# A change to a kernel

A Trainium2 kernel in raw Bass. Each change is traced through the code before it is run; then its result is given, and at the end why.

## The inputs

From the reference program:

~~~python
D_MODEL = 1024
BATCH = 1
SEQ = 512
DEPTH = 2
CHUNK = 64
N_MIXERS = 2
RWKV_HEAD = 64
RWKV_HEADS = D_MODEL // RWKV_HEAD
DECAY_LORA = 64
AAA_LORA = 64
MV_LORA = 32
GATE_LORA = 160
GN_EPS = 64e-5
CONV_WIDTH = 31
FFN_CONV_WIDTH = 3
D_FF = 2816
MEM_TOKENS = 256
XATTN_HEADS = 4
XATTN_HEAD_DIM = D_MODEL // XATTN_HEADS
NORM_EPS = 1e-6
LN_EPS = 1e-5
DEPTH_2 = 1
Q_BLOCK = 128
GLA_HEADS = 4
GLA_DK = 64
GLA_DV = 128
GLA_LOWRANK = 16
GLA_TAU = 16.0
FOX_HEADS = 8
FOX_HD = 64
CONV_W = 3
EPS = 1e-6
GLA_WIDTH = GLA_HEADS * GLA_DV
FOX_WIDTH = FOX_HEADS * FOX_HD
IN_SPLITS = (GLA_HEADS * GLA_DK, GLA_HEADS * GLA_DK, GLA_WIDTH, GLA_WIDTH, GLA_LOWRANK,
             FOX_WIDTH, FOX_WIDTH, FOX_WIDTH, FOX_HEADS, D_MODEL, D_MODEL)
IN_COLS = sum(IN_SPLITS)
IN_OFFSETS = tuple(int(v) for v in np.cumsum(IN_SPLITS)[:-1])
_drawn_inputs = setup_inputs
def setup_inputs(seed=0):
    out = dict(first_inputs(seed))
    for name, value in second_inputs(seed + 1).items():
        if name != "x":
            out[name + "_2"] = value
    return out
def setup_inputs(seed=0):
    import zlib
    import numpy as np
    out = dict(_drawn_inputs(seed))
    spreads = {}
    factors = {'mem_norm_g': 4.211,
     'norm_xattn_g': 6.365,
     'rwkv_w1': 2.908,
     'rwkv_w2': 2.832,
     'rwkv_ln_b': 3.326,
     'conv_b_in': 4.234,
     'conv_ln_b': 4.352,
     'conv_b_out': 2.736,
     'norm_mix_g_2': 3.566,
     'gla_alpha_b_2': 3.462,
     'gla_out_norm_g_2': 8.0,
     'fox_q_norm_g_2': 8.0,
     'fox_k_norm_g_2': 8.0,
     'gate_b_2': 3.801,
     'norm_ffn_g_2': 12.033,
     'conv_b_2': 16.646,
     'norm_final_g_2': 7.821}
    for name, (base, spread) in spreads.items():
        noise = np.random.default_rng([zlib.crc32(name.encode()), seed]).standard_normal(out[name].shape)
        drawn = base * np.exp(spread * noise) if base else spread * noise
        out[name] = __import__('jax').numpy.asarray(drawn.astype(out[name].dtype))
    for name, factor in factors.items():
        out[name] = (out[name] * factor).astype(out[name].dtype)
    return out
~~~

## The kernel

This version passes the check below. Parts that the changes do not touch are left out, as marked.

~~~python
from contextlib import ExitStack
import numpy as np
import concourse.bass as bass
from concourse import mybir
F32 = mybir.dt.float32
F32R = mybir.dt.float32r
ALU = mybir.AluOpType
ACT = mybir.ActivationFunctionType
AX = mybir.AxisListType
P = 128
D = 1024
KT = D // P
T = 512
MEM = 256
# ... lines 15 to 23 left out
ODD = 2
# ... lines 25 to 44 left out
MIXES = "kwagrv"
# ... lines 46 to 69 left out
    core = [(ss // 16 == tt // 16) & (ss < tt),
            (ss // 16 == tt // 16) & (tt < ss),
            (ss // 32 == tt // 32) & (ss // 16 != tt // 16) & (tt < ss),
            (ss // 32 != tt // 32) & (tt < ss),
            ss < tt, ss <= tt, ss == tt]
# ... lines 75 to 98 left out
class Chain:
    def __init__(self, eng, sem):
        self.eng, self.sem, self.base, self.n, self.at = eng, sem, 0, 0, None
# ... lines 102 to 104 left out
    def wait(self, back=0):
        v = self.base + self.n - back
        self.eng.wait_ge(self.sem, v if self.at is None else self.at + v)
    def enter(self, i, stride):
        self.base, self.n, self.at = self.base + self.n, 0, i * stride
    def leave(self, rounds, stride):
        assert self.n == stride, (self.n, stride)
        self.base, self.n, self.at = self.base + stride * rounds, 0, None
class Placed:
    def __init__(self, first, count, others):
        self.first, self.count, self.others = first, count, others
    def __getitem__(self, key):
        return (self.first if key[1] < self.count else self.others)[key]
class Plan:
    def __init__(self):
        self.total, self.first = {}, {}
# ... lines 121 to 129 left out
def build_program(nc, dram):
# ... lines 131 to 150 left out
            plan.take("kv1", tile=12)
            plan.take("kv1b", tile=4)
# ... lines 153 to 155 left out
            plan.take("kv0", tile=16)
# ... lines 157 to 179 left out
    with ctx:
        cursor = [2048]
        def size(shape):
            return 4 * int(np.prod(shape[1:]))
        def at(name, shape, dtype, offset):
            assert offset + size(shape) <= nc.sbuf_usable_end, (name, offset)
            return nc.alloc_sbuf_tensor_at(name, shape, dtype, offset=offset)
        def place(name, shape, dtype=F32):
            t = at(name, shape, dtype, cursor[0])
            cursor[0] += (size(shape) + 31) // 32 * 32
            return t
# ... lines 191 to 195 left out
        xt_at = cursor[0]
        xt = place("xt", [P, KT, T + 1])
        act_at = cursor[0]
        act_odd = place("act_odd", [P, KT, T], F32R)
        cursor[0] += 16384 + 256
        uph, upl = (at("up" + n, [P, KT, T], F32R, act_at + 160 + 16384 * j) for j, n in enumerate("hl"))
        acth, actl = Placed(act_odd, ODD, uph), upl
# ... lines 203 to 205 left out
        omu = at("omu", [P, 7 * KT], F32, 229120)
        tmp_at = cursor[0]
        tmp = place("tmp", [P, 2, T])
        sq_at = cursor[0]
        sq = place("sq", [P, 2, T])
        rstd_at = cursor[0]
        rstd = place("rstd", [P, T])
        zone = cursor[0]
# ... lines 214 to 221 left out
        cursor[0] = zone
        seqs = place("seqs", [P, 5, 16, 4, CH])
        seq = {n: seqs[:, j] for j, n in enumerate("wakrv")}
        v_at = cursor[0] - 16384
        yx_at = cursor[0]
        mixl = {0: place("mixl", [P, KT, T], F32R), 1: actl, 2: at("mixl_a", [P, KT, T], F32R, zone + 16384)}
        mixh = {0: at("mixh", [P, KT, T], F32R, v_at), 1: acth, 2: at("mixh_w", [P, KT, T], F32R, zone)}
        MIX_TO = {"k": 1, "w": 2, "a": 0, "g": 2, "r": 0, "v": 1}
        bsel = at("bsel", [P, 4, P], F32, rstd_at)
        gmidh = place("gmidh", [P, 2, T], F32R)
        gmidl = place("gmidl", [P, 2, T], F32R)
        mid_at = cursor[0]
        bonus = place("bonus", [8, 2, T])
        midh, midl = at("midh", [P, T], F32R, mid_at), at("midl", [P, T], F32R, mid_at + 2048)
        mid_all, gmid_all = at("mid_all", [P, T], F32, mid_at + 2048), at("gmid_all", [P, 2, T], F32, mid_at - 4096)
        plast = place("plast", [P, 16, 4])
        selk = place("selk", [P, 4, 8])
        kk, cs = (at("prep_" + n, [P, 4, T], F32, xt_at + 8192 * j) for j, n in enumerate(("kk", "cs")))
# ... lines 240 to 243 left out
        def core(name, shape):
            r = next(r for r in room if r[0] + size(shape) <= r[1])
            r[0] += size(shape)
            return at("core_" + name, shape, F32, r[0] - size(shape))
# ... lines 248 to 251 left out
        ND, AN0, CC, AT, TF, XX, UU, SS, VS = (both(n, 4) for n in ("nd", "an", "cc", "at", "tf", "x", "u", "s", "vs"))
        T1M, TBZ, WRE = both("t1m", 3, 4), both("tbz", 3, 4), both("wre", 4, 3)
        AN_NEXT, AN, BE, KTV, WA, WR, AK = (both(n, 2, 4) for n in ("an_next", "an12", "be", "ktv", "wa", "wr", "ak"))
        c_post = at("c_post", [P, 5, P], F32, yx_at)
        grs = at("grs", [P, KT, T], F32, zone + 16384)
        bselr = at("bselr", [8, 4, P], F32R, yx_at + 14336)
        bonus_h, bonus_l = (at("bonus_" + n, [8, 2, T], F32R, zone + 8192 + 4096 * j) for j, n in enumerate("hl"))
        cursor[0] = zone
        keys = place("keys", [P, KT, MEM])
        vals = place("vals", [P, KT, MEM])
# ... lines 262 to 270 stand in the diff
        assert cursor[0] == yx_at
        cursor[0] = yx_at + 2048
        meml = place("meml", [P, KT, MEM], F32R)
        meml_end = cursor[0]
        headh = Placed(at("head_odd", [P, KT, T], F32R, meml_end + 352), ODD,
                       at("headh", [P, KT, T], F32R, meml_end + 512))
        headl = at("headl", [P, KT, T], F32R, zone + 32768)
        cursor[0] = zone
        hidh, hidl = place("hidh", [P, FT, T], F32R), place("hidl", [P, FT, T], F32R)
        cu_at = cursor[0]
        cu = place("cu", [P, 4, T + 2])
        firsth, firstl = (at("first" + n, [P, KT, T], F32R, zone + 49504 + 16384 * j) for j, n in enumerate("hl"))
        assert act_at % 512 == 32 and zone % 512 == 192
        cg, cv, sg = (place("ffn_" + n, [P, 2, T]) for n in ("cg", "cv", "sg"))
        acc_y, acc_x = (at("acc_" + n, [P, T], F32, cu_at + 8256 + 2048 * j) for j, n in enumerate("yx"))
        cursor[0] = zone + 49152
        ub = place("ub", [P, KT, T])
        glu = place("glu", [P, KT, T])
        cursor[0] = meml_end
        gp = place("gp", [P, KT, T + CONVW - 1])
        diag = [place("diag1", [P, PETAPS, P])]
        cursor[0] = zone + 24576
        cursor[0] += 4096
        diag.insert(0, place("diag0", [P, PETAPS, P]))
        assert cursor[0] <= zone + 32768
        cursor[0] = zone
# ... lines 297 to 303 left out
        ket_at = cursor[0]
        ket = place("ket", [P, 4, 256])
        hyb_at = cursor[0]
# ... lines 307 to 310 left out
        assert cursor[0] <= 229120
        over = zone + 8192
        ls, le = at("ls", [P, 3, T], F32, over), at("le", [P, 3, T], F32, over + 6144)
        eb = at("eb", [P, 2, T], F32, over + 12288)
        enb = at("enb", [P, 2, T], F32, over + 6144)
        sct = at("sct", [P, 2, T], F32, over)
        states = at("gla_states", [P, NCH - 1, 2, P], F32, over + 4096)
        frs = at("frs", [P, 2, T], F32, over + 12288)
        fp = at("fox_p", [P, 2, 10 * P], F32, zone)
        fpt = at("fox_pt", [P, 2, 10 * P], F32, zone + 10240)
        yh, yl = at("yh", [P, KT, T], F32R, zone), at("yl", [P, KT, T], F32R, zone + 16384)
        gmask = hyb[:, T:T + P]
        hybr = at("hybr", [P, CONST_COLS["c_hybrid"]], F32R, hyb_at)
        ident_r, fmask_r = hybr[:, 0:P], hybr[:, T + P:T + 2 * P]
        cumh, cuml = (at("cum" + n, [P, T], F32R, ket_at + 2048 * j) for j, n in enumerate("hl"))
# ... lines 326 to 335 left out
        def key_square(j):
            return sq[:, j, :] if j < 2 else tmp[:, j - 2, :] if j < 4 else kk[:, j - 4, :]
# ... lines 338 to 349 left out
        val_ready, hi_ready, lo_ready = sem("val_ready"), sem("hi_ready"), sem("lo_ready")
# ... lines 351 to 361 left out
        mean_pe, var_pe, post_v, post_sq, post_ln, post_a, post_y, bonus_pe, bonus_split = (
            sem(n) for n in ("mean_pe", "var_pe", "post_v", "post_sq", "post_ln", "post_a", "post_y", "bonus_pe", "bonus_split"))
# ... lines 364 to 366 left out
        mem_in, mem_out, mem_back = sem("mem_in"), sem("mem_out"), sem("mem_back")
# ... lines 368 to 407 left out
        def _(sp):
            for j in range(4):
                sp.dma_start(xt[:, 2 * j:2 * j + 2, 1:T + 1], dram["x"][:, 2 * j:2 * j + 2, :]).then_inc(x_in[j], 16)
            sp.dma_start(common[:, :], dram["c_common"]).then_inc(common_in, 16)
            sp.dma_start(par[:, 0:NPAR], dram["par"]).then_inc(par_in, 16)
            with sp.Fori(0, UNITS // SLOTS) as i:
                for s in range(SLOTS):
                    sp.wait_ge(split_done, i * SLOTS + s + 1)
                    sp.dma_start(raw[:, s, :], dram["weights"][i * SLOTS + s]).then_inc(raw_in[s], 16)
            for k in (0, 2, 4, 6):
                sp.wait_ge(x_ready, plan("down2", "x") + SC + KT + k + 2)
                sp.dma_start(dram["out"][:, k:k + 2, 0:HALF], xt[:, k:k + 2, 1:HALF + 1]).then_inc(out_in, 16)
            for k in (2, 6):
                sp.wait_ge(x_ready, plan("down2", "x") + SC + 2 * KT + 1 + k + 2)
                sp.dma_start(dram["out"][:, k:k + 2, HALF:T], xt[:, k:k + 2, HALF + 1:T + 1]).then_inc(out_in, 16)
# ... lines 423 to 463 left out
        def _(pe):
# ... lines 465 to 482 left out
            def part(stage, k):
                pe.wait_ge(lo_ready, plan(stage, "split") + k + 1 + SC)
            def dense(stage, source, hi, lo, n=T, units=None, skip=0, also=None):
                u0, t0 = UNIT0[stage] + skip, plan(stage, "tile") + skip
                with pe.Fori(0, (units or dict(STREAM)[stage]) // SLOTS) as i:
                    for s in range(SLOTS):
                        split_unit(i * SLOTS + (u0 + s))
                        free_bank(i * SLOTS + (t0 + s))
                        for k in range(KT):
                            if s == 0:
                                part(source, k)
                            mm = product(bank[(t0 + s) % 4][:, 0:n], (u0 + s) % SLOTS, k,
                                         hi[:, k, 0:n], lo[:, k, 0:n], k == 0, k == KT - 1, rest=rest_at(hi, k))
                        mm.then_inc(units_used, 1)
                        if also:
                            also(i, s)
            def apart(t):
                pe.transpose(bank[t % 4][:, 0:P], ident, ident)
            def tile(stage, j, source, hi, lo, n=T, behind_plain=False):
                u, t = UNIT0[stage] + j, plan(stage, "tile") + j
                split_unit(u)
                free_bank(t)
                if behind_plain:
                    apart(t)
                for k in range(KT):
                    part(source, k)
                    ins = product(bank[t % 4][:, 0:n], u % SLOTS, k, hi[:, k, 0:n], lo[:, k, 0:n],
                                  k == 0, k == KT - 1, rest=rest_at(hi, k))
                ins.then_inc(units_used, 1)
# ... lines 512 to 791 left out
            with pe.Fori(0, NCH - 2) as i:
# ... lines 793 to 839 left out
            for j in range(KT):
                tile("o", j, "post", acth, actl)
                if j == 1:
                    norm_total("norm_mem0", MEM)
            def values_by_token(l):
                for mt in range(2):
                    for c in range(2):
                        for j in range(4):
                            ins = pe.transpose(bank[4 + 2 * mt + c][:, j * P:(j + 1) * P],
                                               vals[:, 4 * c + j, mt * P:(mt + 1) * P], ident)
                        ins.then_inc(vt_mm, 1)
# ... lines 851 to 857 stand in the diff
            def attention(l):
                def scores(h):
                    for tt in range(4):
                        for k in range(2):
                            ins = pe.matmul(bank[4 + tt // 2][:, (tt % 2) * MEM:(tt % 2 + 1) * MEM],
                                            query[:, 2 * h + k, tt * P:(tt + 1) * P], keys[:, 2 * h + k, :],
                                            start=(k == 0), stop=(k == 1))
# ... lines 865 to 869 left out
                if l == 0:
                    dense("q0", "norm_x0", acth, actl, units=4)
# ... lines 872 to 878 left out
                else:
# ... lines 880 to 882 left out
                    tile("q1", 1, "norm_x1", headh, headl, behind_plain=True)
# ... lines 884 to 915 left out
                tile(f"xo{l}", 0, f"heads{l}", headh, headl, behind_plain=True)
                for j in range(1, KT):
                    tile(f"xo{l}", j, f"heads{l}", headh, headl)
            def ffn(l):
# ... lines 920 to 924 left out
                tile(up, 1, norm, firsth, firstl, behind_plain=True)
                tile(up, 2, norm, firsth, firstl)
                dense(up, norm, uph, upl, units=2 * FT - 4, skip=3)
# ... lines 928 to 930 left out
            def convolution():
# ... lines 932 to 946 left out
                norm_total("norm_conv")
                tile("cin", 1, "norm_conv", acth, actl, behind_plain=True)
                for j in range(2, 8):
                    tile("cin", j, "norm_conv", acth, actl)
                for k in range(2, 6):
                    taps(k)
                    for j in (4 + 2 * k, 5 + 2 * k):
# ... lines 954 to 965 stand in the diff
            def hybrid():
                t0 = plan("in2", "tile")
                tile("in2", 0, "norm_h", acth, actl)
                pe.wait_ge(acc_ready, 1)
                pe.matmul(bank[4][:, :], ones, acc_x[:, :], start=True, stop=True)
                pe.matmul(bank[5][:, :], ones, acc_y[:, :], start=True, stop=True).then_inc(sum_mm, 1)
                def inner(skip, n):
                    dense("in2", "norm_h", acth, actl, units=n, skip=skip)
                tile("in2", 1, "norm_h", acth, actl, behind_plain=True)
# ... lines 975 to 993 left out
                tile("in2", 17, "norm_h", acth, actl, behind_plain=True)
# ... lines 995 to 999 left out
                def chunk_kv(c):
                    if c >= 4:
                        pe.wait_ge(kv_ready, c - 3)
                    r = slice(64 * (c % 2), 64 * (c % 2) + 64)
# ... lines 1004 to 1012 left out
                def gla_scores(h):
                    r, p = slice(64 * (h % 2), 64 * (h % 2) + 64), h // 2
                    if h >= 2:
                        pe.wait_ge(gla_scale, h - 1)
                    for tt in range(4):
                        t_ = slice(tt * P, (tt + 1) * P)
                        ins = pe.matmul(bank[4 + h % 2][:, t_], gqk[r, 2 + p, t_], gqk[r, p, t_], start=True, stop=True)
                    ins.then_inc(gs_mm, 1)
                def gla_head(h):
                    r, p = slice(64 * (h % 2), 64 * (h % 2) + 64), h // 2
# ... lines 1023 to 1138 left out
            def last_down():
                u0, t0 = UNIT0["down2"], plan("down2", "tile")
                for m in range(KT - 1):
                    free_bank(t0 + m)
                    for k in range(FT):
# ... lines 1144 to 1146 left out
                        if m == 0:
                            part("up2", k)
# ... lines 1149 to 1152 left out
                for h in range(2):
                    n = slice(h * HALF, (h + 1) * HALF)
# ... lines 1155 to 1184 left out
        def _(act):
            act.sem_inc(evacuated, UC)
            chain = Chain(act, act_chain)
            def hold():
                act.sem_inc(act_held, 1)
            def weight_high(u, i=None, per=SLOTS):
# ... lines 1191 to 1198 left out
                else:
                    act.wait_ge(units_used, i * per + (u + 1))
                    act.wait_ge(raw_in[s], i * (16 * (per // SLOTS)) + (16 * (u // SLOTS) + 16))
                    hold()
                act.activation(wh[:, s, :], raw[:, s, :], ACT.Identity).then_inc(split_hi, 1)
            def square(stage, source, n=T, ready=None):
                with act.Fori(0, KT // 2) as i:
                    for s in range(2):
# ... lines 1207 to 1209 left out
                        hold()
# ... lines 1211 to 1218 left out
            def mix_part(m):
# ... lines 1220 to 1222 left out
                if m >= 2:
                    act.wait_ge(val_ready, plan("mixk", "val") + m - 1)
                act.activation(mixed_part(m), x(k), ACT.Identity, scale=omu[:, c:c + 1]).then_inc(part_ready, 1)
            def mix_high(name, k0, k1):
                to = mixh[MIX_TO[name]]
                for k in range(k0, k1):
                    m = MIXES.index(name) * KT + k
                    act.wait_ge(val_ready, plan("mixk", "val") + m + 1)
                    act.activation(to[:, k, :], mixed_value(m), ACT.Identity).then_inc(hi_ready, 1)
                    if m + 2 < len(MIXES) * KT:
# ... lines 1233 to 1244 stand in the diff
                act.wait_ge(units_used, UNIT0[stage] + j + 1 + UC)
            def seq_tile(stage, i, name, j):
                used(stage, i)
                act.activation(seq[name][:, 8 * (j // 4):8 * (j // 4) + 8, j % 4, :],
                               bank_of(plan(stage, "tile") + i).rearrange("p (c t) -> p c t", t=CH),
                               ACT.Identity).then_inc(evacuated, 1)
# ... lines 1251 to 1256 left out
            def deltas(stage, skip=0, count=8):
                x0 = plan(stage, "x") + skip
                with act.Fori(0, count // 4) as i:
                    for s in range(4):
                        act.wait_ge(x_ready, i * 4 + (x0 + s + 1 + SC))
                        act.sem_inc(evacuated, 1)
                        weight_high(UNIT0[stage] + skip + s + SLOTS, i)
            def deltas_normed(stage, per, norm, gain=None, h=acth, again=None):
                x0, sq0 = plan(stage, "x"), plan(norm, "sq")
                g0, v0 = plan(norm, "split"), plan(norm, "val")
                n = 2 if gain else 1
                def half(i):
                    for s in range(4):
# ... lines 1270 to 1273 left out
                        act.wait_ge(val_ready, i * 4 + (v0 + s + 1))
                        hold()
                        act.activation(h[:, i * 4 + s, :], tmp[:, (g0 + s) % 2, :], ACT.Identity).then_inc(hi_ready, 1)
                        for j in range(n):
                            act.wait_ge(sq_used, i * (4 * n) + (sq0 + n * s + j + 1))
                            hold()
                            act.activation(sq[:, (n * s + j) % 2, :], x(i * 4 + s), ACT.Square,
                                           scale=pc(gain, i * 4 + s) if j else 1.0).then_inc(sq_ready, 1)
                        if again:
                            act.wait_ge(hi_ready, i * 4 + (g0 + s + 1))
                            hold()
# ... lines 1285 to 1287 left out
                if isinstance(h, Placed):
                    half(0)
                    half(1)
                else:
                    with act.Fori(0, 2) as i:
                        half(i)
            def last_deltas():
# ... lines 1295 to 1305 left out
                for h in range(2):
                    act.activation(tmp[:, 0, 0:1], b_eps, ACT.Ln)
                    n = slice(h * HALF, (h + 1) * HALF)
# ... lines 1309 to 1316 left out
            def total_rms(norm, n=T, to=rstd):
# ... lines 1318 to 1320 left out
                act.activation(to[:, 0:n], rstd[:, 0:n], ACT.Exp, scale=-0.5).then_inc(rstd_ready, 1)
# ... lines 1322 to 1325 left out
            act.activation(tmp[:, 0, 0:1], b_eps, ACT.Ln)
# ... lines 1327 to 1341 left out
            act.dma_start(selk[:, :, :], dram["c_prep"].rearrange("p (k h) -> p k h", k=4)).then_inc(selk_in, 16)
            act.dma_start(c_core[:, :, :], dram["c_core"].rearrange("p (k t) -> p k t", t=CH)).then_inc(ccore_in, 16)
            act.dma_start(bsel[:, :, :], dram["c_post"][:, 0:4 * P].rearrange("p (k m) -> p k m", k=4)).then_inc(bsel_in, 16)
# ... lines 1345 to 1409 left out
            def core_evac(g, to, b, c0, c1):
                src = psum.rearrange("p b t -> p (b t)")[:, (4 * g + b) * T + c0:(4 * g + b) * T + c1]
                act.activation(to, src.rearrange("p (j t) -> p j t", t=CH), ACT.Identity).then_inc(core_a[g], 1)
# ... lines 1413 to 1467 left out
            act.dma_start(c_post[:, :, :], dram["c_post"].rearrange("p (k m) -> p k m", k=5)).then_inc(cpost_in, 16)
# ... lines 1469 to 1474 left out
            act.dma_start(xt[:, :, 1:T + 1], dram["x"]).then_inc(xagain_in, 16)
            act.dma_start(mem[:, :, :], dram["mem"]).then_inc(mem_in, 16)
            g0, v0 = plan("post", "split"), plan("post", "val")
# ... lines 1478 to 1491 left out
            def post_high(k):
                act.wait_ge(val_ready, v0 + k + 1)
                act.activation(acth[:, k, :], tmp[:, (g0 + k) % 2, :], ACT.Identity).then_inc(hi_ready, 1)
# ... lines 1495 to 1524 left out
            for k in range(KT):
                squares("norm_mem0", k, mem[:, k, :])
            added_o(0)
            added_o(1)
            total_rms("norm_mem0", MEM)
            high_part("norm_mem0", memh, MEM)
# ... lines 1531 to 1538 left out
            def evac(stage, to, func=ACT.Identity, n=T, count=None, skip=0, bias=None):
                u0, t0 = UNIT0[stage] + skip, plan(stage, "tile") + skip
                with act.Fori(0, (count or dict(STREAM)[stage]) // 4) as i:
                    for s in range(4):
                        act.wait_ge(units_used, i * 4 + (u0 + s + 1 + UC))
                        hold()
                        act.activation(to(i * 4 + skip + s), bank_of(t0 + s)[:, 0:n], func).then_inc(evacuated, 1)
# ... lines 1546 to 1553 left out
            def memory_side():
                def kv_tile(j):
                    act.wait_ge(units_used, UNIT0["kv0"] + j + 1 + UC)
                    act.activation((keys if j < KT else vals)[:, j % KT, :], bank_of(plan("kv0", "tile") + j)[:, 0:MEM],
                                   ACT.Identity).then_inc(evacuated, 1)
                    weight_high(UNIT0["kv0"] + j + SLOTS)
                v0 = plan("norm_x0", "val")
                for j in range(4):
                    kv_tile(j)
                total_rms("norm_x0", to=bank[4])
                for j in range(4, 16):
                    kv_tile(j)
                    if j < 12:
                        act.wait_ge(val_ready, v0 + j - 3)
# ... lines 1568 to 1575 stand in the diff
                    act.wait_ge(smax_ready, 4 * l + h + 1)
                    for tt in range(4):
                        ins = act.activation(prob[:, h % 2, tt, :],
                                             bank[4 + tt // 2][:, (tt % 2) * MEM:(tt % 2 + 1) * MEM], ACT.Exp,
                                             bias=snegm[:, h, tt:tt + 1], scale=1.0 / 16,
                                             accum_out=ssum[:, h, tt:tt + 1])
                    ins.then_inc(p_exp, 1)
# ... lines 1583 to 1594 left out
                for h in range(4):
# ... lines 1596 to 1599 left out
                    for j in range(2 * h, 2 * h + 2):
# ... lines 1601 to 1603 left out
                        act.activation(tmp[:, (g0 + j) % 2, :], bank_of(t), ACT.Identity).then_inc(evacuated, 1)
                        act.wait_ge(evacuated, t + 1 + UC)
                        act.activation(headh[:, j, :], tmp[:, (g0 + j) % 2, :], ACT.Identity).then_inc(hi_ready, 1)
                deltas_normed(f"xo{l}", 1, f"norm_ffn{l}", h=uph, again=firsth)
            def ffn(l):
                total_rms(f"norm_ffn{l}")
                up, c0 = f"up{l}", plan(f"up{l}", "conv")
                g0, v0 = plan(up, "split"), plan(up, "val")
                per = 2 if l < 2 else 1
                with act.Fori(0, FT // 2) as i:
# ... lines 1614 to 1619 left out
                    for s in range(2):
                        act.wait_ge(val_ready, i * 2 + (v0 + s + 1))
                        hold()
                        act.activation(hidh[:, i * 2 + s, :], tmp[:, (g0 + s) % 2, :],
                                       ACT.Identity).then_inc(hi_ready, 1)
                if l == 1:
                    deltas_normed("down1", 3, "norm_h", "final_norm_g")
                elif l == 0:
                    deltas_normed("down0", 3, "norm_conv")
                else:
# ... lines 1630 to 1638 stand in the diff
                    act.activation(glu[:, k, :], glu[:, k, :], ACT.Sigmoid,
                                   bias=pc("conv_b_in", k + KT)).then_inc(sig_ready, 1)
                def weights(k):
                    weight_high(UNIT0["cin"] + 2 * k + SLOTS)
                    weight_high(UNIT0["cin"] + 2 * k + 1 + SLOTS)
                def diagonals(k):
                    if k >= 4:
# ... lines 1646 to 1653 left out
                def kv_tile(stage, j, to):
                    act.wait_ge(units_used, UNIT0[stage] + j + 1 + UC)
                    act.activation(to, bank_of(plan(stage, "tile") + j)[:, 0:MEM], ACT.Identity).then_inc(evacuated, 1)
# ... lines 1657 to 1660 left out
                act.activation(tmp[:, 0, 0:1], b_eps, ACT.Sigmoid)
# ... lines 1662 to 1685 left out
                for j in range(12):
                    kv_tile("kv1", j, (keys if j < KT else vals)[:, j % KT, :])
                    weight_high(UNIT0["kv1"] + j + SLOTS)
# ... lines 1689 to 1692 left out
                act.activation(tmp[:, 0, 0:1], b_eps, ACT.Ln)
                for j in range(3):
                    ln_square(2 * j)
                    ln_square(2 * j + 1)
                    kv_tile("kv1b", j, vals[:, 4 + j, :])
                ln_square(6)
                ln_square(7)
                weight_high(UNIT0["kv1b"] + SLOTS)
                kv_tile("kv1b", 3, vals[:, 7, :])
                weight_high(UNIT0["kv1b"] + 1 + SLOTS)
# ... lines 1703 to 1707 left out
                for k in range(KT):
                    act.wait_ge(lo_ready, g0 + k + 1)
                    act.wait_ge(uc_ready, KT + k + 1)
                    chain.step(act.activation(tmp[:, (g0 + k) % 2, :], ub[:, k, :], ACT.Silu, bias=pc("conv_ln_b", k)))
                    chain.wait()
                    act.activation(acth[:, k, :], tmp[:, (g0 + k) % 2, :], ACT.Identity).then_inc(hi_ready, 1)
                for j in range(2, 4):
                    weight_high(UNIT0["kv1b"] + j + SLOTS)
# ... lines 1716 to 1718 left out
            def hybrid():
                act.wait_ge(x_ready, plan("down1", "x") + KT + SC)
                act.dma_start(hyb[:, :], dram["c_hybrid"]).then_inc(hyb_in, 16)
                act.dma_start(w2g[:, :], dram["w2g"]).then_inc(hyb_in, 16)
# ... lines 1723 to 1838 left out
                for h in range(4):
                    act.activation(acth[:, h, :], gr[:, h, :], ACT.Identity).then_inc(hi_ready, 1)
                fox_exps(1)
                g0 = plan("fox", "split")
                for h in range(8):
# ... lines 1844 to 1853 left out
                    r, p = slice(64 * (h % 2), 64 * (h % 2) + 64), h // 2
                    act.wait_ge(fo_mm, h + 1)
                    act.wait_ge(lo_ready, g0 + p + 1)
                    act.activation(tmp[r, (g0 + p) % 2, :], bank[3 + 4 * (h % 2)][r, :],
                                   ACT.Identity).then_inc(fo_a, 1)
                    if h % 2:
                        act.wait_ge(fo_a, h + 1)
                        act.activation(acth[:, 4 + p, :], tmp[:, (g0 + p) % 2, :], ACT.Identity).then_inc(hi_ready, 1)
                g0, v0 = plan("branch", "split"), plan("branch", "val")
                for k in range(KT):
                    act.wait_ge(val_ready, v0 + k + 1)
                    act.activation(yh[:, k, :], tmp[:, (g0 + k) % 2, :], ACT.Identity).then_inc(hi_ready, 1)
# ... lines 1866 to 1869 left out
            def last_norm():
                for k in (0, 4):
                    act.wait_ge(x_ready, plan("down2", "x") + SC + 2 * KT + 1 + k + 2)
                    act.dma_start(dram["out"][:, k:k + 2, HALF:T], xt[:, k:k + 2, HALF + 1:T + 1]).then_inc(out_in, 16)
# ... lines 1874 to 1884 left out
        def _(dve):
# ... lines 1886 to 1891 left out
            def bank_of(t):
                return bank[t % 4]
            def lows(stage, h, l, i, n=T):
                g = plan(stage, "split")
                for s in range(2):
                    dve.wait_ge(hi_ready, i * 2 + (g + s + 1))
                    dve.tensor_tensor(l[:, i * 2 + s, 0:n], tmp[:, (g + s) % 2, 0:n],
# ... lines 1899 to 1905 stand in the diff
                            out=tmp[:, (plan(stage, "split") + s) % 2, 0:n], in0=source(i * 2 + s),
                            scalar=gain(i * 2 + s), in1=rstd[:, 0:n], op0=mul, op1=mul).then_inc(val_ready, 1)
                    lows(stage, h or acth, l or actl, i, n)
            def added(stage, per, skip, i, s, bias=None):
                xk = xt[:, i * 4 + (skip + s), 1:T + 1]
                dve.wait_ge(units_used, i * (4 * per) + (UNIT0[stage] + (skip + s + 1) * per + UC))
                b = bank_of(plan(stage, "tile") + skip + s)
# ... lines 1913 to 1917 left out
            def residual(stage, skip=0, count=KT):
                with dve.Fori(0, count // 4) as i:
                    for s in range(4):
                        added(stage, 1, skip, i, s)
            def residual_normed(stage, per, norm, gain, acc, col=0, h=acth, l=actl, bias=None, again=None):
# ... lines 1923 to 1926 left out
                def half(i):
                    for s in range(4):
                        k = i * 4 + s
                        xk, t_ = xt[:, k, 1:T + 1], tmp[:, (g0 + s) % 2, :]
# ... lines 1931 to 1933 left out
                        dve.tensor_scalar(t_, xk, pc(gain[0], k + col), pc(gain[1], k) if n == 2 else None,
                                          mul, mul if n == 2 else ALU.bypass).then_inc(val_ready, 1)
                        dve.wait_ge(hi_ready, i * 4 + (g0 + s + 1))
                        dve.tensor_tensor(l[:, k, :], t_, h[:, k, :].bitcast(F32), sub).then_inc(lo_ready, 1)
                        for j, b in enumerate(acc):
# ... lines 1939 to 1944 left out
                if isinstance(h, Placed):
                    half(0)
                    half(1)
                else:
                    with dve.Fori(0, 2) as i:
                        half(i)
            def residual_last():
# ... lines 1952 to 1959 left out
                for h in range(2):
                    n = slice(h * HALF, (h + 1) * HALF)
# ... lines 1962 to 1970 left out
            for j, v in enumerate((EPS, LN_EPS, GN_EPS, 10 * LN2, -3 * LN2, EPS ** 2)):
# ... lines 1972 to 1986 left out
            def mix_value(m):
# ... lines 1988 to 1990 left out
                dve.scalar_tensor_tensor(out=mixed_value(m), in0=xt[:, k, 0:T], scalar=pc("mu", k + MU[name] * KT),
                                         in1=mixed_part(m), op0=mul, op1=add).then_inc(val_ready, 1)
            def mix_low(m):
                to, k = MIX_TO[MIXES[m // KT]], m % KT
                dve.wait_ge(hi_ready, plan("mixk", "split") + m + 1)
# ... lines 1996 to 2092 left out
            def core_add(g, b, half, to, other):
                dve.tensor_tensor(to, quarter(bank[4 * g + b], half), other, add).then_inc(core_v[g], 1)
# ... lines 2095 to 2177 left out
            def post_value(n):
# ... lines 2179 to 2191 left out
                dve.scalar_tensor_tensor(out=chunks(tmp[:, (g0 + n) % 2, :]), in0=v_, scalar=pc("ln_b", n),
                                         in1=chunks(bank_of(plan("g2", "tile") + n)), op0=add, op1=mul).then_inc(val_ready, 1)
            def post_low(k):
                dve.wait_ge(hi_ready, g0 + k + 1)
                dve.sem_inc(evacuated, 1)
                dve.tensor_tensor(actl[:, k, :], tmp[:, (g0 + k) % 2, :], acth[:, k, :].bitcast(F32), sub).then_inc(lo_ready, 1)
# ... lines 2198 to 2209 left out
            chain.step(dve.memset(rstd[:, 0:MEM], 0.0))
            chain.wait()
            for k in range(KT):
                squares_added("norm_mem0", k, MEM)
            for j in range(2):
                added("o", 1, j, 0, 0)
            normed("norm_mem0", lambda k: mem[:, k, :], lambda k: pc("mem_norm_g", k), memh, meml, MEM)
# ... lines 2217 to 2225 left out
            def attention(l):
                if l == 0:
                    s0 = plan("norm_x0", "split")
                    def stream_low(k):
                        dve.wait_ge(hi_ready, s0 + k + 1)
                        dve.tensor_tensor(actl[:, k, :], stream_value(k), acth[:, k, :].bitcast(F32), sub).then_inc(lo_ready, 1)
                    dve.wait_ge(rstd_ready, plan("norm_x0", "rstd") + 1)
                    for k in range(KT):
                        dve.wait_ge(lo_ready, s0 + k + 1)
                        dve.scalar_tensor_tensor(out=stream_value(k), in0=x(k), scalar=pc("norm_xattn_g", k),
                                                 in1=bank[4], op0=mul, op1=mul).then_inc(val_ready, 1)
# ... lines 2237 to 2246 left out
                def soft_max(h):
                    dve.wait_ge(sc_mm, 4 * l + h + 1)
                    chain.step(dve.tensor_reduce(smax[:, h, :], psum[:, 4:6, :].rearrange(
                        "p b (a m) -> p (b a) m", m=MEM), AX.X, ALU.max))
                    chain.wait()
                    dve.tensor_scalar(snegm[:, h, :], smax[:, h, :], -1.0 / 16, None, mul).then_inc(smax_ready, 1)
                def head_lows(h):
                    for j in range(2 * h, 2 * h + 2):
                        dve.wait_ge(hi_ready, g0 + j + 1)
                        dve.tensor_tensor(headl[:, j, :], tmp[:, (g0 + j) % 2, :], headh[:, j, :].bitcast(F32),
# ... lines 2257 to 2262 left out
                def weights_of(h):
                    dve.wait_ge(p_exp, 4 * l + h + 1)
                    chain.step(dve.reciprocal(srec[:, h, :], ssum[:, h, :]))
                    chain.wait()
                    dve.tensor_tensor(prob[:, h % 2, :, :], prob[:, h % 2, :, :],
                                      srec[:, h, :].rearrange("p (a o) -> p a o", o=1).to_broadcast([P, 4, MEM]),
                                      mul).then_inc(p_ready, 1)
                soft_max(1)
                if l:
# ... lines 2272 to 2278 stand in the diff
                    dve.tensor_copy(probt[:, h % 2, 0, :], bank[6]).then_inc(pt_v, 1)
                    if h < 3:
                        weights_of(h + 1)
                    if h < 2:
                        soft_max(h + 2)
                    if h:
# ... lines 2285 to 2287 left out
            def ffn(l):
# ... lines 2289 to 2291 left out
                g0, v0 = plan(f"up{l}", "split"), plan(f"up{l}", "val")
                dve.wait_ge(rstd_ready, plan(f"norm_ffn{l}", "rstd") + 1)
                def scaled(i, s):
# ... lines 2295 to 2297 left out
                    else:
                        dve.wait_ge(val_ready, i * 2 + (v0 - 1 + s // 2))
# ... lines 2300 to 2303 left out
                with dve.Fori(0, FT // 2) as i:
                    chain.enter(i, 8)
                    for s in range(4):
                        col = (i * 2 + s // 2) * 3 + ((s % 2) * FT * 3 + l * 2 * FT * 3)
                        to = (cv if s % 2 else cg)[:, s // 2, :]
                        scaled(i, s)
                        dve.wait_ge(evacuated, i * 4 + (t0 + s + 1 + UC))
                        chain.step(dve.tensor_scalar(to, cu[:, s, 2:T + 2], pc("ffn_dw", col + 2), None, mul))
                    for s in range(4):
                        col = (i * 2 + s // 2) * 3 + ((s % 2) * FT * 3 + l * 2 * FT * 3)
                        to = (cv if s % 2 else cg)[:, s // 2, :]
                        chain.wait(3)
                        chain.step(dve.scalar_tensor_tensor(out=to, in0=cu[:, s, 1:T + 1], scalar=pc("ffn_dw", col + 1),
                                                            in1=to, op0=mul, op1=add))
                    for s in range(4):
                        col = (i * 2 + s // 2) * 3 + ((s % 2) * FT * 3 + l * 2 * FT * 3)
                        to = (cv if s % 2 else cg)[:, s // 2, :]
                        chain.wait(3 - s)
                        dve.scalar_tensor_tensor(out=to, in0=cu[:, s, 0:T], scalar=pc("ffn_dw", col),
                                                 in1=to, op0=mul, op1=add).then_inc(conv_ready, 1)
                    for s in range(2):
# ... lines 2325 to 2327 left out
                        dve.tensor_tensor(tmp[:, (g0 + s) % 2, :], sg[:, s, :], cv[:, s, :], mul).then_inc(val_ready, 1)
# ... lines 2329 to 2337 left out
            def convolution():
# ... lines 2339 to 2342 left out
                def evac(k):
                    for j, to in ((2 * k, gp[:, k, CONVW - 1:]), (2 * k + 1, glu[:, k, :])):
                        dve.wait_ge(units_used, UNIT0["cin"] + j + 1 + UC)
                        dve.tensor_tensor(to, bank_of(t0 + j), rstd[:, :], mul).then_inc(evacuated, 1)
# ... lines 2347 to 2440 left out
                def low(k):
                    dve.wait_ge(hi_ready, g0 + k + 1)
# ... lines 2443 to 2454 left out
            def hybrid():
                t0, u0 = plan("in2", "tile"), UNIT0["in2"]
                dve.wait_ge(rstd_ready, plan("norm_h", "rstd") + 1)
                def scaled(to, j):
                    dve.wait_ge(units_used, u0 + j + 1 + UC)
                    dve.tensor_tensor(to, bank_of(t0 + j), rstd[:, :], mul).then_inc(evacuated, 1)
# ... lines 2461 to 2553 left out
                def fox_lows(p):
                    dve.wait_ge(hi_ready, g0 + p + 1)
# ... lines 2556 to 2569 left out
                for h in range(4):
                    dve.wait_ge(hi_ready, plan("gla", "split") + h + 1)
# ... lines 2572 to 2587 left out
                with dve.Fori(0, KT // 2) as i:
                    for s in range(2):
# ... lines 2590 to 2597 left out
                        dve.tensor_tensor(tmp[:, (g0 + s) % 2, :], ga, gb, add).then_inc(val_ready, 1)
                    lows("branch", yh, yl, i)
                residual_normed("out2", 1, "norm_ffn2", ["norm_ffn_g_2"], [rstd], 0, uph, upl, again=firstl)
            def ffn2(scaled):
                t0, v0, g0 = plan("up2", "tile"), plan("up2", "val"), plan("up2", "split")
                with dve.Fori(0, FT // 2) as i:
# ... lines 2604 to 2621 left out
                    for s in range(2):
# ... lines 2623 to 2625 left out
                        dve.tensor_tensor(tmp[:, (g0 + s) % 2, :], sg[:, s, :], cu[:, 2 * s + 1, 2:T + 2],
                                          mul).then_inc(val_ready, 1)
# ... lines 2628 to 2716 left out
def kernel(**inputs):
# ... lines 2718 to 2721 left out
    dram = {n[3:]: nc.dram_tensor(n, a.shape, F32, kind="ExternalInput").ap() for n, a in arrays.items()}
    dram["out"] = nc.dram_tensor("out_x", (P, KT, T), F32, kind="ExternalOutput").ap()
    dram["memn"] = nc.dram_tensor("memn", (2, P, KT, MEM), F32, kind="Internal").ap()
# ... lines 2725 to 2728 left out
~~~

## The check

Each version is built for the chip and then run in the instruction-level simulator with its race detector on. The run must end, and the outputs must be finite and agree with the reference within bounds. A version can fail by a data race, a semaphore race, a deadlock, NaN or inf, wrong values, a read of memory that it has not written, or a refusal by the build. The simulator fills memory that was never written with NaN and refuses most reads of bytes that still belong to an earlier tile. The race detector takes semaphore waits and drains, with what follows from them, as order. Queue order serves between TensorE's matmuls and transposes, except in the row-tile case below; on another engine it does not order a compute instruction's write after an earlier compute instruction's read, whatever the distance. It also counts as data races, when nothing orders them, two engines on one PSUM bank and 32-partition quadrant, reads included; two matmuls from different row tiles of one tiling mode into one bank and quadrant; and two Pool instructions in which different Q7 cores both read or both write the same 16 partitions, the cores being counted from each operand's start partition. A wait on an engine's compute instruction covers its earlier compute instructions. Most reads of SBUF or PSUM bytes last written under another tensor's name are refused, padding included.

## Change 1, to the kernel above

~~~diff
--- before.py
+++ after.py
@@ -262,9 +262,11 @@
         vtok = place("vtok", [P, 2, D])
         cursor[0] += 4096
         smax, snegm, ssum, srec = (place("soft_" + n, [P, 4, 4]) for n in ("max", "negm", "sum", "rec"))
-        cursor[0] = zone + 32768
+        cursor[0] = zone + 32256
         mem = place("mem", [P, KT, MEM])
-        memh = place("memh", [P, KT, MEM], F32R)
+        memh = Placed(at("mem_odd", [P, KT, MEM], F32R, cursor[0] + 352), ODD,
+                      at("memh", [P, KT, MEM], F32R, cursor[0] + 512))
+        cursor[0] += 512 + 8192
         query = place("query", [P, KT, T])
         prob = place("prob", [P, 2, 4, MEM])
         probt = place("probt", [P, 2, 2, T])
@@ -851,7 +853,10 @@
             def memory_side():
                 dense("kv0", "norm_mem0", memh, meml, n=MEM, units=4)
                 norm_total("norm_x0")
-                dense("kv0", "norm_mem0", memh, meml, n=MEM, units=12, skip=4)
+                tile("kv0", 4, "norm_mem0", memh, meml, n=MEM, behind_plain=True)
+                dense("kv0", "norm_mem0", memh, meml, n=MEM, units=8, skip=5)
+                for j in range(13, 16):
+                    tile("kv0", j, "norm_mem0", memh, meml, n=MEM)
                 pe.wait_ge(lo_ready, plan("norm_x0", "split") + KT + SC)
                 pe.wait_ge(evacuated, plan("kv0", "tile") + 16 + UC)
                 values_by_token(0)
@@ -954,12 +959,15 @@
                         tile("cin", j, "norm_conv", acth, actl)
                 taps(6)
                 taps(7)
-                pe.wait_ge(mem_back, 32)
-                dense("kv1", "norm_mem0", memh, meml, n=MEM)
+                pe.wait_ge(mem_back, 48)
+                tile("kv1", 0, "norm_mem0", memh, meml, n=MEM, behind_plain=True)
+                dense("kv1", "norm_mem0", memh, meml, n=MEM, units=8, skip=1)
+                for j in range(9, 12):
+                    tile("kv1", j, "norm_mem0", memh, meml, n=MEM)
                 mean(0, 6)
                 mean(6, KT).then_inc(mean_mm, 1)
                 for j in range(4):
-                    tile("kv1b", j, "norm_mem0", memh, meml, n=MEM)
+                    tile("kv1b", j, "norm_mem0", memh, meml, n=MEM, behind_plain=j == 0)
                 norm_total("ln")
                 dense("cout", "ln", acth, actl)
                 values_by_token(1)
@@ -1233,12 +1241,10 @@
                         mix_part(m + 2)
             def high_part(stage, to, n=T, count=KT):
                 g0, v0 = plan(stage, "split"), plan(stage, "val")
-                with act.Fori(0, count // 2) as i:
-                    for s in range(2):
-                        act.wait_ge(val_ready, i * 2 + (v0 + s + 1))
-                        hold()
-                        act.activation(to[:, i * 2 + s, 0:n], tmp[:, (g0 + s) % 2, 0:n],
-                                       ACT.Identity).then_inc(hi_ready, 1)
+                for k in range(count):
+                    act.wait_ge(val_ready, v0 + k + 1)
+                    hold()
+                    act.activation(to[:, k, 0:n], tmp[:, (g0 + k) % 2, 0:n], ACT.Identity).then_inc(hi_ready, 1)
             def bank_of(t):
                 return bank[t % 4]
             def used(stage, j=0):
@@ -1568,8 +1574,10 @@
                         act.activation(acth[:, j - 4, :], stream_value(j - 4), ACT.Identity).then_inc(hi_ready, 1)
                     if j == 4:
                         act.wait_ge(lo_ready, plan("norm_mem0", "split") + KT + SC)
-                        for part, kept in enumerate((memh, meml)):
-                            act.dma_start(dram["memn"][part], kept[:, :, :].bitcast(F32)).then_inc(mem_out, 16)
+                        for part, kept, b in ((0, memh.first, slice(0, ODD)), (0, memh.others, slice(ODD, KT)),
+                                              (1, meml, slice(0, KT))):
+                            act.dma_start(dram["memn"][part][:, b, :],
+                                          kept[:, b, :].bitcast(F32)).then_inc(mem_out, 16)
                 values_by_token(0)
             def attention(l):
                 def exps(h):
@@ -1630,9 +1638,10 @@
                     last_deltas()
             def convolution():
                 act.wait_ge(x_ready, plan("down0", "x") + KT + SC)
-                act.wait_ge(mem_out, 32)
-                for part, kept in enumerate((memh, meml)):
-                    act.dma_start(kept[:, :, :].bitcast(F32), dram["memn"][part]).then_inc(mem_back, 16)
+                act.wait_ge(mem_out, 48)
+                for part, kept, b in ((0, memh.first, slice(0, ODD)), (0, memh.others, slice(ODD, KT)),
+                                      (1, meml, slice(0, KT))):
+                    act.dma_start(kept[:, b, :].bitcast(F32), dram["memn"][part][:, b, :]).then_inc(mem_back, 16)
                 total_rms("norm_conv")
                 def sigmoid(k):
                     act.wait_ge(evacuated, plan("cin", "tile") + 2 * k + 2 + UC)
@@ -1899,7 +1908,7 @@
                                       h[:, i * 2 + s, 0:n].bitcast(F32), sub).then_inc(lo_ready, 1)
             def normed(stage, source, gain, h=None, l=None, n=T):
                 dve.wait_ge(rstd_ready, plan(stage, "rstd") + 1)
-                with dve.Fori(0, KT // 2) as i:
+                for i in range(KT // 2):
                     for s in range(2):
                         dve.wait_ge(lo_ready, i * 2 + (plan(stage, "split") + s + 1))
                         dve.scalar_tensor_tensor(
@@ -2272,7 +2281,7 @@
                     queries(7, 8)
                 weights_of(0)
                 if l == 0:
-                    dve.wait_ge(mem_out, 32)
+                    dve.wait_ge(mem_out, 48)
                 g0 = plan(f"heads{l}", "split")
                 for h in range(4):
                     dve.wait_ge(pt_mm, 4 * l + h + 1)
~~~

### Trace

1. The diff, in order.
 - Layout: `mem` moves from zone+32768 to zone+32256. `memh` becomes a `Placed` of `mem_odd` (cursor+352) and `memh` (cursor+512).
 - PE `memory_side`: kv0's 12 units become tile 4 (behind a plain transpose), a dense run of 8 and tiles 13 to 15.
 - PE convolution: `mem_back` 48, kv1 split into 1 + 8 + 3, and a plain transpose before kv1b tile 0.
 - ACT `high_part`: the hardware loop is unrolled.
 - ACT save of `memn`: three DMAs, `mem_out` total 48.
 - ACT reload: three DMAs, `mem_back` total 48.
 - DVE `normed`: unrolled.
 - DVE attention: waits for `mem_out` 48.

2. New addresses. `keys`, `vals` and `vtok` take 8192 bytes each, so the cursor is zone+24576. The 4096 gap gives 28672 and four soft tensors of 64 bytes give 28928. `mem` holds 8*256*4 = 8192 bytes: zone+32256 to 40448. `mem_odd` is at zone+40800 and `memh` at zone+40960. The cursor becomes 32256+8192+512+8192 = 49152, the old value. `query`, `prob` and `probt` add 32768, giving 81920. `seqs` is `[P, 5, 16, 4, CH]`; eight chunks of CH fill a 512-column bank, so CH is 64 and the size is 81920. `assert cursor[0] == yx_at` holds.

3. Do the two names of `memh` collide? With `ODD` = 2, `mem_odd` is used for k = 0, 1: zone+40800 to 42848. `memh` is used for k = 2 to 7: zone+43008 to 49152. They are disjoint, begin after `mem` ends at 40448 and stop where `query` begins.

4. Does `mem` in its new place meet another live tensor? Within the memory side, nothing sits between 28928 and 32256. `diag0` may reach zone+32768, but belongs to the later convolution. Before the memory side, the bytes 32256 to 32768 belong to the region of `seqs` index 1 ("a", 16384 to 32768). `grs = at("grs", [P, KT, T], F32, zone + 16384)` also fills 8*512*4 = 16384 bytes, ending exactly at zone+32768. The old `mem` started at that end. The new one shares 512 bytes: `grs[:, 7, 384:512]` against `mem[:, 0, 0:128]`.

5. When is `mem` filled? ACT issues `act.dma_start(c_post...)`, then six unprinted lines, then the `xt` reload and `act.dma_start(mem[:, :, :], dram["mem"]).then_inc(mem_in, 16)`. Only after that come `g0, v0 = plan("post", "split"), plan("post", "val")` and `post_high`. The DMA is therefore issued ahead of the post stage's printed value and split work on this queue.

6. When is `grs` live? It is laid out beside `c_post`, `bselr` and the bonus splits, and covers all eight tiles. Its name parallels `frs` and `rstd`, which suggests the group norm's reciprocal deviation. The lines that write and read it are left out. The semaphores `mean_pe`, `post_v`, `post_sq`, `var_pe`, `post_ln`, `post_a`, `post_y` describe mean, variance, Ln, Exp and product. The mean needs `c_post`, which was requested only a few lines before `mem`, so these tensors are most likely written after the `mem` DMA was issued.

7. Could something order the pair? A DMA's data counts as landed only once its full semaphore count is reached (the Trainium skill, DMA page), and ACT order does not supply that. `mem_in` is naturally needed by `squares("norm_mem0", k, mem[:, k, :])`, which stands after the post stage. The old layout needed no earlier wait, since old `mem` touched only the "k" region, past the end of `grs`. The diff adds no wait on `mem_in` before the post stage and does not move the DMA. With `grs` tile 7 written or read there, the DMA write and the engine access have no order. If an unseen wait did order them, `mem[:, 0, 0:128]` would carry bytes written under the name `grs`, and the squares read would be refused.

8. PE kv0. Units 0 to 3 dense, 4 by tile, 5 to 12 dense, 13 to 15 by tile: 16 in all. In `dense` with skip 5, the first trip covers units 5 to 8 and the last 9 to 12; banks are (t0+s)%4, unchanged by a trip of four. `tile` increments `units_used` once each. Counts match the consumer `kv_tile`.

9. PE kv1. 1 + 8 + 3 = 12, agreeing with `plan.take("kv1", tile=12)`. kv1b keeps its four. The transpose in `apart` follows `free_bank(t)`, and the product starts with k == 0, so its output is overwritten. Its weights in `raw`/`wh` are not touched.

10. ACT `high_part`, k = 0, 3, 7: waits v0+1, v0+4, v0+8, reading tmp slots g0, g0+1, g0+1 mod 2. The old loop gives the same because a trip advances two. `hold()` still runs once per tile. Unrolling lets `key[1] < self.count` see a Python integer. DVE `normed` likewise hands `lows` an integer i, and `h or acth` keeps a `Placed`, which defines no length.

11. Save: `memn[0]` gets 0:2 and 2:8, `memn[1]` all; three increments of 16 make 48. DVE waits for 48 before its heads, whose `headl` covers zone+32768 to 49152. The reload waits for 48 as well and writes under the same names; PE waits for 48 before kv1. These counts close.

12. Weighing. The placements of `memh`, tile counts and DMA totals hold. The 512 bytes of `mem` taken from the end of `grs` have no printed guard, and the input DMA may be in flight when the post stage would use them. The detector should meet that unordered pair before the ownership of the bytes matters. A late read of foreign bytes ranks second. Unprinted lines leave some doubt. The forecast is a data race between the `mem` load and the last tile of `grs`.

Verdict before the run: it fails with a data race (chance of passing: 15 in 100).

### Result

The version failed with a data race.

~~~text
RaceCondition: Single-core race (core 0)
WRITE(grs_119) without proper synchronization with prior op WRITE(mem_130) that updates mem_in to 16, but this WRITE only waited on mem_in >= 0. The prior op is SDMA packets on HWDGE queue of Activation (qActDynamicHW) engines 0,1,2,3,4,5,6,7,8,9,10,11,12,13,14,15 (#5 on engine 0).
Prior Instruction I-15978 : ACT DMACopy out=[dt.float32@mem_130_set:[[2048, 128], [1, 2048]]] in=[dt.float32@in_mem_set:[[2048, 128], [1, 2048]]] queue=qActDynamicHW mode=Copy oob_is_err=True cce_op=AluOpType.bypass single_packet=False ant_dge_precooked=True  update:S[mem_in]+=16
Current Instruction I-16032 : ACT Activation wait:S[var_pe]>=8 out=[dt.float32@grs_119_set+3584:[[4096, 128], [1, 512]]] in=[dt.float32@psum_set+3584:[[4096, 128], [1, 512]], dt.float32@par_56_set+867:[[871, 128], [1, 1]], 0.015625, 0] func=ActivationFunctionType.Ln  update:S[post_ln]++1
~~~

## Trying a fix

Steps 4 to 7 found this. The `mem` load, I-15978, may still be in flight when ACT's I-16032 writes tile 7, element 3584, of `grs`. The load must follow the last `grs` read, likely in `post_value`; the `val_ready` wait of `post_high(7)` supplies that without moving any tensor.

~~~diff
--- before.py
+++ after.py
@@ -1480,5 +1480,4 @@
             act.activation(bonus_h[:, :, :], bonus[0:8, :, :], ACT.Identity).then_inc(bonus_split, 1)
             act.dma_start(xt[:, :, 1:T + 1], dram["x"]).then_inc(xagain_in, 16)
-            act.dma_start(mem[:, :, :], dram["mem"]).then_inc(mem_in, 16)
             g0, v0 = plan("post", "split"), plan("post", "val")
             def squared(k):
@@ -1498,4 +1497,6 @@
             def post_high(k):
                 act.wait_ge(val_ready, v0 + k + 1)
+                if k == KT - 1:
+                    act.dma_start(mem[:, :, :], dram["mem"]).then_inc(mem_in, 16)
                 act.activation(acth[:, k, :], tmp[:, (g0 + k) % 2, :], ACT.Identity).then_inc(hi_ready, 1)
             for k in range(4):
~~~

The eighth post value is DVE's last, so its wait puts the load behind the `grs` reads and, through them, behind ACT's writes. `mem` then owns the shared 512 bytes before the squares read them, and `mem_in` still totals 16. The main risk is a left-out wait on `mem_in` ahead of `post_high(7)`, which would deadlock; it more likely stands beside the squares. A hidden fault in the split `memh` is less likely. Chance of passing: 74 in 100.

The patched version passed the check.

The run confirms that the load behind `post_high(7)`'s wait is ordered against `grs`, and that no left-out wait on `mem_in` deadlocks it; the patched version was not run on a chip. The patch cures the fault and keeps the whole layout. It gives up the load's overlap with the post stage's earlier work. That the last `grs` read stands in `post_value`, and that the eighth value is DVE's last, were guesses at left-out lines, which the pass supports but does not show.

## Why change 1 failed

The deciding rule is that only the full completion count shows that a DMA's data has landed (the Trainium skill, the page on DMA); the order of issue on the ACT queue does not. Before the change the layout alone protected these lines: `mem` began exactly where `grs` ended, so the early load needed no wait against `grs`.

A chip can be harmed too (not run): whichever write lands last destroys the other's 512 bytes per partition. If the load lands first, the memory input is corrupted before `squares("norm_mem0", k, mem[:, k, :])`; if it lands last, the group norm's tile 7 may be.

The trace in hindsight. The decisive work was steps 4 to 7: the shared 512 bytes, then the early load with no printed wait before the post stage. Recounting gives the trace's addresses, tile counts and DMA totals again. Steps 6 and 7 rested on left-out lines for when `grs` is written; the message settles that with the Ln behind `var_pe`. The second possibility in step 7, a refusal over bytes of another name, was conditional on an unseen wait that came before the post stage's use of `grs`. The patched version keeps the shared bytes but loads them behind the post values, so that `mem` is their last writer before the squares, and it passes.

To carry over. When a buffer filled by an early-issued DMA is moved even a few hundred bytes, compare its new bytes with every tensor laid over them whose reads or writes may not be finished when the DMA is issued. Those that touch the shared bytes before the last use of the data loaded there must be ordered ahead of the load. A wait on the DMA's semaphore in front of a later write orders the pair, but that write would still destroy data that is yet to be read.
